# A change to a kernel

A Trainium2 kernel in raw Bass. Each change is traced through the code before it is run; then its result is given, and at the end why.

## The inputs

From the reference program:

~~~python
D_MODEL = 1024
BATCH = 1
SEQ = 1024
DEPTH = 1
ATT_HEADS = 6
ATT_HEAD_DIM = 64
ATT_WIDTH = ATT_HEADS * ATT_HEAD_DIM
IDX_HEADS = 4
IDX_DIM = 64
TOPK_MAX = 256
QBLOCK = 32
POOL_GROUPS = 4
POOL_GROUP_DIM = 64
POOL_WIDTH = POOL_GROUPS * POOL_GROUP_DIM
POOL_WINDOWS = (2, 4, 8, 16)
GLA_HEADS = 4
GLA_DK = 48
GLA_DV = 96
GLA_KEY_WIDTH = GLA_HEADS * GLA_DK
GLA_VAL_WIDTH = GLA_HEADS * GLA_DV
GLA_GATE_RANK = 16
GLA_TAU = 16.0
GLA_CHUNK = 64
MIX_WIDTH = ATT_WIDTH + POOL_WIDTH + GLA_VAL_WIDTH
EPS = 1e-6
IN_SPLITS = (
    ATT_WIDTH, ATT_WIDTH, ATT_WIDTH, ATT_WIDTH,
    IDX_HEADS * IDX_DIM, IDX_DIM, IDX_HEADS,
    POOL_WIDTH, POOL_WIDTH,
    GLA_KEY_WIDTH, GLA_KEY_WIDTH, GLA_VAL_WIDTH,
    GLA_GATE_RANK, GLA_VAL_WIDTH,
)
IN_WIDTH = sum(IN_SPLITS)
kernel_name = "hybrid_dsa_pool_gla_parallel"
_drawn_inputs = setup_inputs
def setup_inputs(seed: int = 0) -> dict:
    key = jax.random.key(seed)
    ks = jax.random.split(key, 12)
    f32 = jnp.float32
    x = jax.random.normal(ks[0], (BATCH, SEQ, D_MODEL), f32)
    norm_g = 1.0 + 0.05 * jax.random.normal(ks[1], (DEPTH, D_MODEL), f32)
    w_in = jax.random.normal(ks[2], (DEPTH, D_MODEL, IN_WIDTH), f32) * D_MODEL ** -0.5
    att_q_gain = 1.0 + 0.05 * jax.random.normal(ks[3], (DEPTH, ATT_HEAD_DIM), f32)
    att_k_gain = 1.0 + 0.05 * jax.random.normal(ks[4], (DEPTH, ATT_HEAD_DIM), f32)
    pool_w = jax.random.normal(ks[5], (DEPTH, POOL_GROUPS, POOL_GROUP_DIM, POOL_GROUP_DIM), f32) * POOL_GROUP_DIM ** -0.5
    pool_scale = 1.0 + 0.1 * jax.random.normal(ks[6], (DEPTH, POOL_WIDTH), f32)
    gla_w_gate = jax.random.normal(ks[7], (DEPTH, GLA_GATE_RANK, GLA_KEY_WIDTH), f32) * GLA_GATE_RANK ** -0.5
    gla_b_gate = 0.1 * jax.random.normal(ks[8], (DEPTH, GLA_KEY_WIDTH), f32)
    gla_out_gain = 1.0 + 0.05 * jax.random.normal(ks[9], (DEPTH, GLA_DV), f32)
    w_out = jax.random.normal(ks[10], (DEPTH, MIX_WIDTH, D_MODEL), f32) * MIX_WIDTH ** -0.5
    return {"x": x, "norm_g": norm_g, "w_in": w_in, "att_q_gain": att_q_gain,
            "att_k_gain": att_k_gain, "pool_w": pool_w, "pool_scale": pool_scale,
            "gla_w_gate": gla_w_gate, "gla_b_gate": gla_b_gate,
            "gla_out_gain": gla_out_gain, "w_out": w_out}
def setup_inputs(seed=0):
    import zlib
    import numpy as np
    out = dict(_drawn_inputs(seed))
    spreads = {}
    factors = {'att_q_gain': 8.0,
     'att_k_gain': 8.0,
     'gla_b_gate': 3.658,
     'gla_out_gain': 3.138,
     'pool_scale': 3.318}
    for name, (base, spread) in spreads.items():
        noise = np.random.default_rng([zlib.crc32(name.encode()), seed]).standard_normal(out[name].shape)
        drawn = base * np.exp(spread * noise) if base else spread * noise
        out[name] = __import__('jax').numpy.asarray(drawn.astype(out[name].dtype))
    for name, factor in factors.items():
        out[name] = (out[name] * factor).astype(out[name].dtype)
    return out
~~~

## The kernel

This version passes the check below. Parts that the changes do not touch are left out, as marked.

~~~python
from contextlib import ExitStack
import numpy as np
import concourse.bass as bass
from concourse import mybir
F32 = mybir.dt.float32
F32R = mybir.dt.float32r
BF16 = mybir.dt.bfloat16
U32 = mybir.dt.uint32
I32 = mybir.dt.int32
U8 = mybir.dt.uint8
ALU = mybir.AluOpType
ACT = mybir.ActivationFunctionType
AX = mybir.AxisListType
P = 128
S = 1024
D = 1024
T = S // P
K = D // P
EPS = 1e-6
HEADS, HD = 6, 64
PAIRS = HEADS // 2
IH, IDIM = 4, 64
TOPK = 256
T0 = TOPK // P
TS = T - T0
GH, GK, GV, RANK = 4, 48, 96, 16
GP = 64
TAU = 16.0
CH = 64
WB = 384
NEG = -3.0e38
NEGM = -1.0e30
IDXW = IH * IDIM + IDIM + IH + RANK
C0 = IDXW
CW = 3 * WB
A0 = C0 + CW
AW = 4 * WB
B0 = A0 + AW
BW = 512
WCOLS = B0 + 2 * WB
BLOCK_AT = [0] + [C0 + WB * i for i in range(3)] + [A0 + WB * i for i in range(6)]
BLOCK_W = [IDXW] + [WB] * 8 + [BW - WB]
NBLK = len(BLOCK_W)
NC_UNITS = 3 * T
MOFF = [P * t * (t + 1) // 2 for t in range(T + 1)]
SOFF = [MOFF[t] - MOFF[T0] for t in range(T + 1)]
PADL = 16
CI, CC, CTI, CTS, CON, CCH, CNT, CW1 = 0, 128, 256, 384, 512, 640, 642, 674
CONSTS = 676
class Chain:
    def __init__(self, engine, sem, after_loop_wait=None):
        self.engine, self.sem, self.n, self.off = engine, sem, 0, 0
        self.after_loop_wait = after_loop_wait
    def step(self, ins):
        ins.then_inc(self.sem, 1)
        self.n += 1
    def wait(self):
        self.engine.wait_ge(self.sem, self.off + self.n)
        if self.after_loop_wait and not isinstance(self.off, int):
            self.after_loop_wait(self.engine)
    def link(self, ins):
        self.step(ins)
        self.wait()
    def loop(self, i, stride):
        self.off, self.began, self.stride = i * stride, self.n, stride
    def end(self, rounds):
        assert self.n - self.began == self.stride, (self.n - self.began, self.stride)
        self.off = 0
        self.n += self.stride * (rounds - 1)
def program(nc, d):
    ctx = ExitStack()
    with ctx:
        def sb(name, shape, dt=F32):
            return ctx.enter_context(nc.sbuf_tensor(name, shape, dt))
        def sem(name):
            return ctx.enter_context(nc.semaphore(name))
# ... lines 77 to 116 left out
        def place(items):
            with ExitStack() as layer:
                at = 0
                for name, shape, dt, first in sorted(items, key=lambda x: x[3]):
                    assert first >= at, (name, first, at)
                    if first > at:
                        layer.enter_context(nc.sbuf_tensor(f"gap_{name}", [P, first - at], U8))
                    placed[name] = layer.enter_context(nc.sbuf_tensor(name, shape, dt))
                    size = int(np.prod(shape[1:])) * {F32: 4, F32R: 4, BF16: 2, U8: 1}[dt]
                    at = first + (size + 31) // 32 * 32
                    placed.setdefault("top", 0)
                    placed["top"] = max(placed["top"], at)
        SC, RL, EV, GL = 124 * kib, 141 * kib, 150 * kib, 156 * kib
        place([("hT_hi", [P, K, S], F32R, 0), ("hT_lo", [P, K, S], F32R, 32 * kib),
# ... lines 131 to 133 left out
               ("evac", [P, 4, WB], F32, EV),
               ("stage", [P, 2, 6, P], F32, GL), ("iqT", [P, IH, TS * P], F32R, GL + 6 * kib),
               ("ikT", [P, 2, S], F32R, GL + 18 * kib)])
        g = GL
        gla = []
        for name, shape, dt in (
                ("gin", [P, 2, CW], F32), ("ggs", [P, RANK], F32), ("ggT", [RANK + 1, P], F32), ("nl", [P, GH, GP], F32),
                ("sp_a", [P, GH, GK], F32), ("sp_r", [P, GH, GK], F32), ("eb", [P, GH, GK], F32),
                ("enb", [P, GH, GK], F32), ("ed", [P, GH, GK], F32), ("qs", [P, GH, GP], F32),
                ("ks", [P, GH, GP], F32), ("kd", [P, GH, GP], F32), ("qkT", [P, 2, 4, P], F32),
                ("kv", [P, 2, 2, 2, GV], F32), ("state", [P, 5, 2, GV], F32),
                ("att", [P, GH, P], F32), ("osb", [P, 2, GH, GV], F32), ("osq", [P, GH, GV], F32),
                ("yT", [P, 3, P], F32)):
            gla.append((name, shape, dt, g))
            g += int(np.prod(shape[1:])) * 4
        place(gla)
        place([("xT_raw", [P, 4, S], F32, SC), ("x_ring", [P, 2, D], F32, RL)])
        place([("uT", [P, 2, PADL + S], F32, SC), ("zT", [P, 2, S], F32, SC + 8320),
               ("win", [P, 2, PADL + S], F32, RL)])
        place([("rdiag", [P, T, P], F32, RL), ("rstdB", [P, S], F32, EV), ("wpd", [P, 2, P], F32, EV + 4 * kib)])
        place([("wo_hi", [P, K, 512], F32R, 0), ("wo_lo", [P, K, 512], F32R, 16 * kib),
               ("wo_raw", [P, 4, 512], F32, 32 * kib), ("mixA", [P, PAIRS, S], F32, 40 * kib),
               ("kT", [P, 2, 2, S], F32R, 56 * kib), ("v", [P, T, PAIRS * P], F32, 72 * kib),
               ("qT", [P, 2, S], F32R, 88 * kib), ("prob", [P, 3, S], F32, 96 * kib),
               ("oT_a", [P, S], F32, 108 * kib), ("gate", [P, T, PAIRS * P], F32, 112 * kib),
               ("mix_raw", [P, K - PAIRS, S], F32, 124 * kib), ("oT_b", [P, S], F32, 144 * kib),
               ("probT", [P, 2, T, P], F32, 148 * kib),
               ("raw_qk", [P, 2, T, P], F32, GL), ("sq", [P, 2, T, P], F32, GL + 8 * kib),
               ("qk_st", [P, 2, 2, T, P], F32, GL + 16 * kib)])
        place([("mix_hi", [P, K, S], F32R, 52 * kib), ("mix_lo", [P, K, S], F32R, 84 * kib),
               ("res", [P, 4, 512], F32, 116 * kib), ("outb", [P, 4, 512], F32, 148 * kib),
               ("wo_hi2", [P, K, 512], F32R, GL), ("wo_lo2", [P, K, 512], F32R, GL + 16 * kib)])
        v_ = placed
        hT_hi, hT_lo, w_hi, w_lo, w_raw = (v_[n] for n in ("hT_hi", "hT_lo", "w_hi", "w_lo", "w_raw"))
        scores, relus, evac, stage, iqT, ikT = (v_[n] for n in ("scores", "relus", "evac", "stage", "iqT", "ikT"))
        (gin, ggs, ggT, nl, sp_a, sp_r, eb, enb, ed, qs, ks, kd, qkT, kv, state, att, osb, osq, yT) = (
            v_[n[0]] for n in gla)
        xT_raw, x_ring, uT, zT, win, rdiag, rstdB, wpd = (
            v_[n] for n in ("xT_raw", "x_ring", "uT", "zT", "win", "rdiag", "rstdB", "wpd"))
        (wo_hi, wo_lo, wo_raw, mixA, qT, kT, prob, probT, v, gate, raw_qk, sq, qk_st, mix_hi, mix_lo, res,
         outb, mix_raw, wo_hi2, wo_lo2) = (v_[n] for n in (
             "wo_hi", "wo_lo", "wo_raw", "mixA", "qT", "kT", "prob", "probT", "v", "gate", "raw_qk", "sq",
             "qk_st", "mix_hi", "mix_lo", "res", "outb", "mix_raw", "wo_hi2", "wo_lo2"))
        oT = [v_["oT_a"], v_["oT_b"]]
        relu_flat = relus[:, :, :].rearrange("p a n -> p (a n)")
        seen = relu_flat.bitcast(U8)
        whole = ctx.enter_context(nc.sbuf_tensor("region", [P, v_["top"]], U8))
        del whole
        pA = ctx.enter_context(nc.psum_tensor("pA", [P, 2, 512], F32))
        pB = ctx.enter_context(nc.psum_tensor("pB", [P, 2, 512], F32))
        p4, p5, p6, p7 = (ctx.enter_context(nc.psum_tensor(f"p{i}", [P, 512], F32)) for i in range(4, 8))
        bank = [pA[:, 0, :], pA[:, 1, :], pB[:, 0, :], pB[:, 1, :], p4[:, :], p5[:, :], p6[:, :], p7[:, :]]
        proj_c = nc.dram_tensor("proj_c", [S, CW], F32).ap()
        proj_a = nc.dram_tensor("proj_a", [S, AW], F32).ap()
        pool_d = nc.dram_tensor("pool_d", [2, P, S], F32).ap()
        gla_d = nc.dram_tensor("gla_d", [3, P, P + S], F32).ap()
        const_in = sem("const_in")
        xT_in = [sem(f"xT_in{i}") for i in range(4)]
        x_in = [sem(f"x_in{i}") for i in range(2)]
        w_in = [sem(f"w_in{k}") for k in range(K)]
        hT_ready, w_ready = sem("hT_ready"), sem("w_ready")
        x_squared, rstd_ready = sem("x_squared"), sem("rstd_ready")
        idx_made, idx_staged, idx_turned, idx_kept = (
            sem("idx_made"), sem("idx_staged"), sem("idx_turned"), sem("idx_kept"))
        dots_made, dots_relu, dots_added = sem("dots_made"), sem("dots_relu"), sem("dots_added")
        proj_made, proj_kept = sem("proj_made"), sem("proj_kept")
        spilled = [sem(f"spilled{i}") for i in range(4)]
        mask_ready = sem("mask_ready")
        dve_done, act_done, pool_done = sem("dve_done"), sem("act_done"), sem("pool_done")
        gin_in = [sem(f"gin_in{i}") for i in range(2)]
        ggs_ready = sem("ggs_ready")
        ggT_made, z_made, sums_made, qkT_made, att_made, o_made, y_turned = (
            sem(n) for n in ("ggT_made", "z_made", "sums_made", "qkT_made", "att_made", "o_made", "y_turned"))
        ggT_kept, sp_kept, exps_kept, qkT_kept, att_kept, o_kept, y_kept = (
            sem(n) for n in ("ggT_kept", "sp_kept", "exps_kept", "qkT_kept", "att_kept", "o_kept", "y_kept"))
        nl_done, scaled_done, state_done, masked_done, y_done = (
            sem(n) for n in ("nl_done", "scaled_done", "state_done", "masked_done", "y_done"))
        kv_kept, y_out, gla_clear = sem("kv_kept"), sem("y_out"), sem("gla_clear")
        rdiag_ready, rstdB_made, rstdB_ready = sem("rdiag_ready"), sem("rstdB_made"), sem("rstdB_ready")
        wpd_clear, wpd_in = sem("wpd_clear"), sem("wpd_in")
        pf_made, pf_kept, silu_done = sem("pf_made"), sem("pf_kept"), sem("silu_done")
        pooled_done, yb_made, yb_done, yb_out = sem("pooled_done"), sem("yb_made"), sem("yb_done"), sem("yb_out")
        qk_in, v_in, z_in = sem("qk_in"), sem("v_in"), sem("z_in")
        qk_squared, qk_summed, qk_split = sem("qk_squared"), sem("qk_summed"), sem("qk_split")
        qk_normed = sem("qk_normed")
        turned, kept_act, kept_dve, swapped = sem("turned"), sem("kept_act"), sem("kept_dve"), [sem(f"swapped{i}") for i in range(2)]
        logits_made, logits_read, max_ready, prob_done = (
            sem(n) for n in ("logits_made", "logits_read", "max_ready", "prob_done"))
        pv_made, pv_kept, gate_silu, gate_done, mixA_done = (
            sem(n) for n in ("pv_made", "pv_kept", "gate_silu", "gate_done", "mixA_done"))
        passed = sem("passed")
        wo_in = [sem(f"wo_in{i}") for i in range(4)]
        wo_ready = sem("wo_ready")
        mix_in = sem("mix_in")
        mixhi_ready, mixlo_ready, out_made, out_added = (
            sem("mixhi_ready"), sem("mixlo_ready"), sem("out_made"), sem("out_added"))
        res_in = [sem(f"res_in{i}") for i in range(4)]
        out_out = [sem(f"out_out{i}") for i in range(4)]
        block = ctx.enter_context(nc.Block())
        SMALL = 8 * 16
        NU = NC_UNITS + 4 * T
        NDOT = TS * IH
        NBK = NU // 4 * 16
        OUT_ORDER = [3, 4, 5, 6, 7, 0, 1, 2]
        OUT_TILES = [0, 1, 2, 3, 6, 4, 5, 7]
        YB_BANK = [1, 3, 6, 7]
        def flat(ap):
            return ap.rearrange("p a n -> p (a n)")
        def tiles(t0, n=1):
            return slice(t0 * P, (t0 + n) * P)
        def idx_kept_after(t):
            return t + 1 if t < T0 else T0 + 2 * (t + 1 - T0)
        def groups(t):
            return [range(a, min(a + 4, t + 1)) for a in range(0, t + 1, 4)]
        STEPS = HEADS * T
        TILE_ORDER = list(range(T))
        def tile_of(s):
            return TILE_ORDER[s % T]
        QK_ROUND = 10
        head_group, prob_group, gate_group, plan = {}, {}, {}, []
        group_no = 0
        for i in range(-1, STEPS + 4):
            todo = []
            if i == -1:
                todo += [("head", (0, n)) for n in range(4)]
            elif i // T + 1 < HEADS and 3 <= i % T < 7:
                todo.append(("head", (i // T + 1, i % T - 3)))
            if i > 3 and (i - 3) % (2 * T) == 0:
                todo += [("gate", ((i - 3) // (2 * T) - 1, n)) for n in range(2)]
            if 2 <= i < STEPS + 2:
                todo += [("prob", (i - 2, tuple(grp))) for grp in groups(tile_of(i - 2))]
            for kind, what in todo:
                {"head": head_group, "prob": prob_group, "gate": gate_group}[kind][what] = group_no + todo.index((kind, what))
            plan.append([(group_no + n, kind, what) for n, (kind, what) in enumerate(todo)])
            group_no += len(todo)
        by_act = [False] * group_no
        for todo in plan:
            for no, kind, what in todo:
                by_act[no] = kind != "gate" and no % 2 == 0
        def wait_kept(engine, no):
            engine.wait_ge(kept_act if by_act[no] else kept_dve, sum(a == by_act[no] for a in by_act[:no + 1]))
        def group_bank(no):
            return bank[(4, 5, 7)[no % 3]]
        def last_prob_group(s):
            return max(no for (step, _), no in prob_group.items() if step == s)
        def alone(engine):
            engine.sem_inc(passed, 1)
        @block.sync
        def _(sp):
            def load_w(n_at, width, k):
                return sp.dma_start(w_raw[:, k, 0:width], d["w"][k * P:(k + 1) * P, n_at:n_at + width])
            sp.dma_start(norm_g[:, :], d["norm_g"]).then_inc(const_in, 16)
            for k in range(K):
                if k >= 4:
                    sp.wait_ge(hT_ready, k - 3)
                sp.dma_start(xT_raw[:, k % 4, :], d["xT"][k * P:(k + 1) * P, :]).then_inc(xT_in[k % 4], 16)
                load_w(0, BLOCK_W[0], k).then_inc(w_in[k], 16)
            for name, dst in (("const", const[:, :]), ("qgain", qgain[:, :]), ("kgain", kgain[:, :]),
                              ("gain_o", gain_o[:, :]), ("pscale", pscale[:, :]),
                              ("w_gate", wg[0:RANK, :]), ("b_gate", wg[RANK:RANK + 1, :])):
                sp.dma_start(dst, d[name]).then_inc(const_in, 16)
            for t in range(T):
                if t >= 2:
                    sp.wait_ge(x_squared, t - 1)
                sp.dma_start(x_ring[:, t % 2, :], d["x"][tiles(t), :]).then_inc(x_in[t % 2], 16)
                sp.wait_ge(w_ready, t + 1)
                load_w(BLOCK_AT[1], WB, t).then_inc(w_in[t], 16)
            for k in range(K):
                sp.wait_ge(w_ready, K + k + 1)
                load_w(BLOCK_AT[2], WB, k).then_inc(w_in[k], 16)
            for n in range(1, 4):
                for t in range(T):
                    u = (n - 1) * T + t
                    sp.wait_ge(proj_kept, u + 1)
                    sp.dma_start(proj_c[tiles(t), (n - 1) * WB:n * WB], evac[:, u % 4, :]).then_inc(spilled[u % 4], 16)
                    sp.wait_ge(w_ready, K * (n + 1) + t + 1)
                    load_w(BLOCK_AT[n + 2], WB, t).then_inc(w_in[t], 16)
            for i in range(4):
                sp.wait_ge(spilled[i], NC_UNITS // 4 * 16)
            with sp.Fori(0, 2) as it:
                for b in range(2):
                    blk = it * 2 + b
                    for j in range(2):
                        sp.wait_ge(y_done, it * 4 + (2 * b + j) + 1)
                        sp.dma_start(gin[:, j, :], proj_c[bass.ds((blk * 2 + j) * P, P), :]).then_inc(gin_in[j], 16)
                    for t in range(T):
                        sp.wait_ge(proj_kept, it * 16 + (NC_UNITS + 8 * b + t + 1))
                        sp.dma_start(proj_a[tiles(t), bass.ds(blk * WB, WB)], evac[:, t % 4, :]).then_inc(spilled[t % 4], 16)
                        sp.wait_ge(w_ready, it * 16 + (K * (5 + b) + t + 1))
                        sp.dma_start(w_raw[:, t, :], d["w"][t * P:(t + 1) * P, bass.ds(blk * WB + (A0 + 2 * WB), WB)]).then_inc(w_in[t], 16)
                        if t in (0, 7):
                            j = t // 7
                            sp.wait_ge(y_kept, it * 4 + (2 * b + j + 2))
                            alone(sp)
                            sp.dma_start(gla_d[:, :, bass.ds((blk * 2 + j) * P, P)].rearrange("c p n -> p c n"),
                                         yT[:, :, :]).then_inc(y_out, 16)
            for i in range(4):
                sp.wait_ge(spilled[i], NBK)
            sp.wait_ge(y_kept, T + 2)
            sp.dma_start(gla_d[:, :, S:S + P].rearrange("c p n -> p c n"), yT[:, :, :]).then_inc(y_out, 16)
            sp.wait_ge(y_out, (T + 2) * 16)
            for w in range(2):
                sp.dma_start(raw_qk[:, w, :, :], proj_a[:, w * WB:w * WB + P].rearrange("(t p) n -> p t n", p=P)).then_inc(qk_in, 16)
            sp.wait_ge(wpd_clear, 1)
            for grp in range(4):
                o = HD * (grp % 2)
                sp.dma_start(wpd[o:o + HD, grp // 2, o:o + HD], d["pool_w"][grp]).then_inc(wpd_in, 16)
            def load_qk(p):
                for w in range(2):
                    sp.dma_start(raw_qk[:, w, :, :], proj_a[:, w * WB + p * P:w * WB + p * P + P].rearrange("(t p) n -> p t n", p=P)).then_inc(qk_in, 16)
            sp.wait_ge(qk_normed, 1)
            load_qk(1)
            sp.wait_ge(pf_made, 6)
            sp.wait_ge(w_ready, NBLK * K)
            sp.dma_start(gate[:, :, :], proj_a[:, 3 * WB:4 * WB].rearrange("(t p) n -> p t n", p=P)).then_inc(z_in, 16)
            def load_wo(n):
                k, half = n % K, n // K
                if n >= 4:
                    sp.wait_ge(wo_ready, n - 3)
                sp.dma_start(wo_raw[:, n % 4, :], d["w_out"][OUT_ORDER[k] * P:(OUT_ORDER[k] + 1) * P,
                                                            512 * half:512 * half + 512]).then_inc(wo_in[n % 4], 16)
            def swap(h):
                for half in range(2):
                    wait_kept(sp, head_group[h, 1 + 2 * half])
                    cols = slice(512 * half, 512 * half + 512)
                    for a, b in ((0, HD), (HD, 0)):
                        sp.dma_start(kT[a:a + HD, h % 2, 1, cols].bitcast(F32), kT[b:b + HD, h % 2, 0, cols].bitcast(F32)).then_inc(swapped[half], 16)
            swap(0)
            sp.wait_ge(pf_made, 8)
            sp.dma_start(v[:, :, :], proj_a[:, 2 * WB:3 * WB].rearrange("(t p) n -> p t n", p=P)).then_inc(v_in, 16)
            for n in range(4):
                load_wo(n)
            for u in range(4):
                sp.wait_ge(yb_done, u + 1)
                sp.dma_start(pool_d[u // 2, :, 512 * (u % 2):512 * (u % 2) + 512], zT[:, u // 2, 512 * (u % 2):512 * (u % 2) + 512]).then_inc(yb_out, 16)
            swap(1)
# ... lines 370 to 373 left out
            for h in range(2, HEADS):
                swap(h)
                if h == 2:
                    sp.wait_ge(yb_out, 4 * 16)
                    for n in range(K - PAIRS):
                        sp.dma_start(mix_raw[:, n, :], pool_d[n] if n < 2 else gla_d[n - 2, :, P:]).then_inc(mix_in, 16)
                if h == 3:
                    for n in range(8, 12):
# ... lines 382 to 385 left out
            def out_at(u):
                return (tiles(OUT_TILES[u]), slice(0, 512)) if u < T else (tiles(u - T), slice(512, 1024))
            for u in range(4):
                sp.dma_start(res[:, u, :], d["x"][out_at(u)]).then_inc(res_in[u], 16)
# ... lines 390 to 397 left out
        def _(pe):
            def project(out, t, buf, width, first_k=0, last_k=K, ready=None):
                for k in range(first_k, last_k):
                    if ready is not None:
                        pe.wait_ge(w_ready, ready + k + 1)
                    for n, (a, w) in enumerate(((hT_hi, w_hi), (hT_hi, w_lo), (hT_lo, w_hi))):
                        last = nc.tensor.matmul(out, a[:, k, tiles(t)], w[:, buf, k, 0:width],
                                                start=(k == 0 and n == 0), stop=(k == K - 1 and n == 2))
                return last
# ... lines 407 to 414 left out
            for t in range(T):
# ... lines 416 to 420 left out
                for m in range(2):
                    last = nc.tensor.transpose(bank[t if t < T0 else t - T0][:, m * P:(m + 1) * P], stage[:, t % 2, 4 + m, :], ident)
                last.then_inc(idx_turned, 1)
            pe.wait_ge(idx_kept, idx_kept_after(T - 1))
            def dots(n):
                t, h = T0 + n // IH, n % IH
                width = (t + 1) * P
                if n >= 2:
                    pe.wait_ge(dots_relu, n - 1)
                dst = (pA, pB)[n % 2]
                for c in range(0, width, 512):
                    w = min(512, width - c)
                    for m in range(2):
                        last = nc.tensor.matmul(dst[:, c // 512, 0:w], iqT[:, h, (t - T0) * P:(t - T0 + 1) * P],
                                                ikT[:, m, c:c + w], start=(m == 0), stop=(m == 1))
                last.then_inc(dots_made, 1)
            for n in range(1, 4):
                for t in range(T):
# ... lines 439 to 442 left out
                    if u >= 2:
                        pe.wait_ge(proj_kept, u - 1)
                    project(bank[4 + u % 2][:, 0:WB], t, n % 2, WB, ready=n * K if t == 0 else None).then_inc(proj_made, 1)
            pe.wait_ge(dots_relu, NDOT)
            pe.wait_ge(gla_clear, 1)
# ... lines 448 to 494 left out
                    if j == 0:
                        pe.wait_ge(kv_kept, i + 2)
                    for h in (0, 2, 1, 3):
                        p, hh = h // 2, h % 2
                        rows = slice(GP * hh, GP * hh + GK)
                        cols = slice(GV * p, GV * p + GV)
                        o_bank = bank[3 * (1 + hh)]
                        nc.tensor.matmul(o_bank[:, cols], att[:, h, :], gin[:, j, WB + GV * h:WB + GV * h + GV],
                                         start=True, stop=False, skip_group_check=True)
                        for c in range(2):
                            last = nc.tensor.matmul(o_bank[CH * c:CH * c + CH, cols], qkT[rows, j, p, CH * c:CH * c + CH],
                                                    state[rows, 2 * j + c, p, :], start=False, stop=(c == 1), skip_group_check=True)
                    last.then_inc(o_made, 1)
                if stage_no == 7:
                    pe.wait_ge(y_done, i + 3)
                    for c in range(3):
                        last = nc.tensor.transpose(bank[3 * j][:, c * P:(c + 1) * P], flat(osb[:, j, :, :])[:, c * P:(c + 1) * P], ident)
                    last.then_inc(y_turned, 1)
            with pe.Fori(0, 2) as it:
                for b in range(2):
                    for t in range(T):
                        pe.wait_ge(proj_kept, it * 16 + (NC_UNITS + 8 * b + t - 1))
                        project(bank[4 + t % 2][:, 0:WB], t, b, WB, ready=it * 16 + K * (4 + b) if t == 0 else None).then_inc(proj_made, 1)
                        if t == 0:
                            gla(7, it * 4 + (2 * b - 1), 1, None)
                        if t < 6:
                            gla(t + 1, it * 4 + 2 * b, 0, it * 2 + b)
                        if 0 < t < 7:
                            gla(t, it * 4 + (2 * b + 1), 1, it * 2 + b)
                        if t == 7:
                            gla(7, it * 4 + 2 * b, 0, None)
            for u in range(8):
                m, half = u // 2, u % 2
                if u == 1:
                    gla(7, T - 1, 1, None)
                    pe.wait_ge(rdiag_ready, 1)
                    pe.wait_ge(y_kept, T + 1)
                    for c in range(2):
                        last = nc.tensor.matmul(pA[:, c, :], ones, flat(rdiag[:, 4 * c:4 * c + 4, :]), start=True, stop=True)
                    last.then_inc(rstdB_made, 1)
                if u == 6:
                    pe.wait_ge(w_ready, 10 * K)
                if u < 2:
                    pe.wait_ge(proj_kept, NU)
                else:
                    pe.wait_ge(pf_kept, u - 1)
                buf, col = (0, m * P) if m < 3 else (1, 0)
                for k in range(K):
                    if u == 0:
                        pe.wait_ge(w_ready, 8 * K + k + 1)
                    for n, (w, a) in enumerate(((w_hi, hT_hi), (w_hi, hT_lo), (w_lo, hT_hi))):
                        last = nc.tensor.matmul(bank[4 + u % 2], w[:, buf, k, col:col + P], a[:, k, 512 * half:512 * half + 512],
                                                start=(k == 0 and n == 0), stop=(k == K - 1 and n == 2))
                last.then_inc(pf_made, 1)
            def turn(no, kind, what):
                if no >= 3:
                    wait_kept(pe, no - 3)
                if kind == "head":
                    (h, n), w = what, what[1] % 2
                    sources = [qk_st[:, w, h % 2, 4 * (n // 2) + i, :] for i in range(4)]
                    if n == 0:
                        pe.wait_ge(qk_split, h + 1)
                elif kind == "prob":
                    sources = [prob[:, what[0] % 3, kt * P:(kt + 1) * P] for kt in what[1]]
                    pe.wait_ge(prob_done, what[0] + 1)
                else:
                    p, n = what
                    sources = [gate[:, 4 * n + i, p * P:(p + 1) * P] for i in range(4)]
                    pe.wait_ge(gate_done, p + 1)
                for n, src in enumerate(sources):
                    last = nc.tensor.transpose(group_bank(no)[:, n * P:(n + 1) * P], src, ident)
                last.then_inc(turned, 1)
            def logits(s):
                h, t = s // T, tile_of(s)
                if s >= 2:
                    pe.wait_ge(logits_read, s - 1)
                for half in range(2):
                    if s % T != min(n for n in range(T) if TILE_ORDER[n] // 4 >= half):
                        continue
                    wait_kept(pe, head_group[h, 2 * half])
                    wait_kept(pe, head_group[h, 2 * half + 1])
                    pe.wait_ge(swapped[half], 32 * (h + 1))
                width = (t + 1) * P
                dst = (pA, pB)[s % 2]
                for c in range(0, width, 512):
                    w = min(512, width - c)
                    for m in range(2):
                        last = nc.tensor.matmul(dst[:, c // 512, 0:w], qT[:, h % 2, tiles(t)], kT[:, h % 2, m, c:c + w],
                                                start=(m == 0), stop=(m == 1))
                last.then_inc(logits_made, 1)
            def pv(s):
                h, t = s // T, tile_of(s)
                if s == 0:
                    pe.wait_ge(v_in, 16)
                if s >= 1:
                    pe.wait_ge(pv_kept, s)
                for grp in groups(t):
                    wait_kept(pe, prob_group[s, tuple(grp)])
                rows = slice(HD * (h % 2), HD * (h % 2) + HD)
                for kt in range(t + 1):
                    last = nc.tensor.matmul(bank[6][rows, 0:P], v[:, kt, HD * h:HD * h + HD],
                                            probT[:, s % 2, kt, :], start=(kt == 0), stop=(kt == t))
                last.then_inc(pv_made, 1)
            pe.wait_ge(pf_kept, 8)
            for group in plan[0]:
                turn(*group)
            pe.wait_ge(wpd_in, 4 * 16)
            for u in range(4):
                m, half = u // 2, u % 2
                pe.wait_ge(pooled_done, m + 1)
                if u == 3:
                    wait_kept(pe, 2)
                nc.tensor.matmul(bank[YB_BANK[u]], wpd[:, m, :], uT[:, m, PADL + 512 * half:PADL + 512 * half + 512],
                                 start=True, stop=True).then_inc(yb_made, 1)
            for i in range(STEPS + 3):
                if i < STEPS:
                    logits(i)
                if i == 2:
                    pe.wait_ge(yb_done, 4)
                for group in plan[i + 1]:
                    turn(*group)
                if i >= 3:
                    pv(i - 3)
            def out(t, k, w_hi_, w_lo_):
                for n, (a, w) in enumerate(((mix_hi, w_hi_), (mix_hi, w_lo_), (mix_lo, w_hi_))):
                    last = nc.tensor.matmul(bank[t], a[:, k, tiles(t)], w[:, k, :],
                                            start=(k == 0 and n == 0), stop=(k == K - 1 and n == 2))
                return last
            for k in range(K):
                pe.wait_ge(wo_ready, k + 1)
                pe.wait_ge(mixhi_ready, k + 1)
                pe.wait_ge(mixlo_ready, k + 1)
                for t in OUT_TILES:
                    if k == 0 and t == 0:
                        pe.wait_ge(logits_read, STEPS)
                    if k == 0 and t == 6:
                        for group in plan[STEPS + 4]:
                            turn(*group)
                        pe.wait_ge(pv_kept, STEPS)
                    if k == 0 and t in (4, 5, 7):
                        for no in range(group_no - 3, group_no):
                            if (4, 5, 7)[no % 3] == t:
                                wait_kept(pe, no)
                    last = out(t, k, wo_hi, wo_lo)
                    if k == K - 1:
                        last.then_inc(out_made, 1)
            for t in range(T):
                if t == 0:
                    pe.wait_ge(wo_ready, 2 * K)
                pe.wait_ge(out_added, OUT_TILES.index(t) + 1)
                for k in range(K):
                    last = out(t, k, wo_hi2, wo_lo2)
                last.then_inc(out_made, 1)
        @block.scalar
        def _(act):
            own = Chain(act, act_done)
            for t in range(T):
                act.wait_ge(x_in[t % 2], 16 * (t // 2 + 1))
                nc.scalar.activation(x_ring[:, t % 2, :], x_ring[:, t % 2, :], ACT.Square,
                                     accum_out=ssx[:, t:t + 1]).then_inc(x_squared, 1)
            for s, n in ((y_kept, 1), (y_out, 16)):
                act.sem_inc(s, n)
            for t in range(T):
                act.wait_ge(idx_turned, t + 1)
                if t >= T0:
                    nc.scalar.activation(iqT[:, :, (t - T0) * P:(t - T0 + 1) * P],
                                         bank[t].rearrange("p (h n) -> p h n", h=IH), ACT.Copy).then_inc(idx_kept, 1)
                nc.scalar.activation(ikT[:, :, tiles(t)],
                                     bank[t if t < T0 else t - T0][:, 0:2 * P].rearrange("p (m n) -> p m n", m=2),
                                     ACT.Copy).then_inc(idx_kept, 1)
            def relu(n):
                t = T0 + n // IH
                act.wait_ge(dots_made, n + 1)
                if n >= 2:
                    act.wait_ge(dots_added, n - 1)
                src = flat((pA, pB)[n % 2][:, :, :])
                nc.scalar.activation(relus[:, n % 2, 0:(t + 1) * P], src[:, 0:(t + 1) * P], ACT.Relu).then_inc(dots_relu, 1)
            def keep(u_off, u, t, func, spills):
                act.wait_ge(proj_made, u_off + (u + 1))
                if spills is not None:
                    act.wait_ge(spilled[u % 4], spills)
                nc.scalar.activation(evac[:, u % 4, :], bank[4 + u % 2][:, 0:WB], func,
                                     scale=rstd[:, t:t + 1]).then_inc(proj_kept, 1)
            for n in range(1, 4):
                for t in range(T):
                    u = (n - 1) * T + t
                    if n == 1 and t < TS:
                        for h in range(IH):
                            relu(t * IH + h)
                    keep(0, u, t, ACT.Silu if n == 3 else ACT.Copy, 16 * (u // 4) if u >= 4 else None)
            act.wait_ge(gla_clear, 1)
            def turn_in(i, tile_at):
                nc.scalar.activation(ggs[:, :], gg[:, bass.ds(tile_at, 1), :].rearrange("p a n -> p (a n)"), ACT.Copy).then_inc(ggs_ready, 1)
            def gla(stage_no, i, j):
                if stage_no == 1:
                    act.wait_ge(ggT_made, i + 1)
                    nc.scalar.activation(ggT[0:RANK, :], bank[0][0:RANK, 0:P], ACT.Copy).then_inc(ggT_kept, 1)
                if stage_no == 2:
                    act.wait_ge(z_made, i + 1)
                    z = bank[1][:, 0:GH * GK].rearrange("p (h n) -> p h n", h=GH)
                    nc.scalar.activation(sp_r[:, :, :], z, ACT.Relu, scale=-1.0)
                    own.link(nc.scalar.activation(sp_a[:, :, :], z, ACT.Abs))
                    own.link(nc.scalar.activation(sp_a[:, :, :], sp_a[:, :, :], ACT.Exp, scale=-1.0))
                    nc.scalar.activation(sp_a[:, :, :], sp_a[:, :, :], ACT.Ln, bias=1.0).then_inc(sp_kept, 1)
                if stage_no == 3:
                    act.wait_ge(sums_made, i + 1)
                    upto = bank[2][:, 0:256].rearrange("p (h n) -> p h n", h=GH)[:, :, 0:GK]
                    after = bank[2][:, 256:512].rearrange("p (h n) -> p h n", h=GH)[:, :, 0:GK]
                    nc.scalar.activation(eb[:, :, :], upto, ACT.Exp, scale=-1.0 / TAU)
                    nc.scalar.activation(enb[:, :, :], upto, ACT.Exp, scale=1.0 / TAU)
                    nc.scalar.activation(ed[:, :, :], after, ACT.Exp, scale=-1.0 / TAU)
                    nc.scalar.activation(gdec[:, :], bank[0][:, 0:4], ACT.Exp, scale=-1.0 / TAU).then_inc(exps_kept, 1)
                if stage_no == 4:
                    act.wait_ge(qkT_made, i + 1)
                    src = bank[3].rearrange("p (a n) -> p a n", a=4)
                    nc.scalar.activation(qkT[:, j, 0:2, :], src[:, 0:2, :], ACT.Copy, scale=float(GK) ** -0.5)
                    nc.scalar.activation(qkT[:, j, 2:4, :], src[:, 2:4, :], ACT.Copy).then_inc(qkT_kept, 1)
                    for c in range(2):
                        last = nc.scalar.activation(flat(kv[:, j, c, :, :]), bank[6 + c][:, 0:2 * GV], ACT.Copy)
                    last.then_inc(kv_kept, 1)
                if stage_no == 5:
                    act.wait_ge(att_made, i + 1)
                    for hh in range(2):
                        dst = att[:, :, :].rearrange("p (a b) n -> p b a n", b=2)[:, hh]
                        src = bank[2 - hh][:, 0:2 * P].rearrange("p (a n) -> p a n", a=2)
                        for c in range(2):
                            r = slice(CH * c, CH * c + CH)
                            last = nc.scalar.activation(dst[r, :, r], src[r, :, r], ACT.Copy)
                    last.then_inc(att_kept, 1)
                if stage_no == 6:
                    act.wait_ge(o_made, i + 1)
                    for h in range(GH):
                        nc.scalar.activation(osq[:, h, :], bank[3 * (1 + h % 2)][:, GV * (h // 2):GV * (h // 2) + GV], ACT.Square,
                                             accum_out=gss[:, j, h:h + 1])
# ... lines 729 to 760 left out
            def squares(p):
                act.wait_ge(qk_in, p * 32 + 32)
                for w in range(2):
                    last = nc.scalar.activation(flat(sq[:, w, :, :]), flat(raw_qk[:, w, :, :]), ACT.Square)
                last.then_inc(qk_squared, 1)
            def mix_high(k):
                c = OUT_ORDER[k]
                if c >= PAIRS:
                    act.wait_ge(mix_in, 16 * (K - PAIRS))
                if k == 1:
                    act.wait_ge(pv_made, STEPS)
                if c < PAIRS:
                    act.wait_ge(mixA_done, c + 1)
                src = mix_raw[:, k, :] if c >= PAIRS else mixA[:, c, :]
                nc.scalar.activation(mix_hi[:, k, :], src, ACT.Copy).then_inc(mixhi_ready, 1)
            squares(0)
# ... lines 777 to 783 left out
            def keep_groups(i):
                for no, kind, what in plan[i + 1]:
                    if by_act[no]:
                        act.wait_ge(turned, no + 1)
                        if kind == "head":
                            (h, n) = what
                            dst = (kT[:, h % 2, 0, :] if n % 2 else qT[:, h % 2, :])[:, 512 * (n // 2):512 * (n // 2) + 512]
                        else:
                            s, grp = what
                            dst = flat(probT[:, s % 2, grp[0]:grp[-1] + 1, :])
# ... lines 794 to 823 left out
        def _(dve):
# ... lines 825 to 849 left out
            for n in range(NDOT):
# ... lines 851 to 854 left out
                if h == 0:
                    vec.tensor_scalar(sc, relus[:, n % 2, 0:(t + 1) * P], wgt, None, ALU.mult).then_inc(dots_added, 1)
                else:
                    dve.wait_ge(dots_added, n)
                    vec.scalar_tensor_tensor(out=sc, in0=relus[:, n % 2, 0:(t + 1) * P], scalar=wgt, in1=sc,
# ... lines 860 to 865 left out
            def count(thresholds, op, dst):
                for t in range(T0, T):
                    at = thresholds if isinstance(thresholds, float) else thresholds[:, t - T0:t - T0 + 1]
                    last = vec.tensor_scalar(out=seen[:, SOFF[t]:SOFF[t + 1]], in0=scores[:, SOFF[t]:SOFF[t + 1]], scalar1=at,
                                             scalar2=None, op0=op, op1=ALU.add, accum_out=dst[:, t - T0:t - T0 + 1])
                link(last)
# ... lines 872 to 886 left out
            for t in range(T0, T):
# ... lines 888 to 890 left out
                link(vec.tensor_scalar(eq, sc, thr[:, at], None, ALU.is_equal))
                link(vec.tensor_tensor_scan(out=upto, data0=eq, data1=eq, initial=0.0, op0=ALU.add, op1=ALU.max))
                link(vec.scalar_tensor_tensor(out=eq, in0=upto, scalar=need[:, at], in1=eq, op0=ALU.is_le, op1=ALU.mult))
                link(vec.scalar_tensor_tensor(out=upto, in0=sc, scalar=thr[:, at], in1=eq, op0=ALU.is_gt, op1=ALU.add))
# ... lines 895 to 906 left out
            def keep(u):
                dve.wait_ge(pf_made, u + 1)
                m, half = u // 2, u % 2
                cols = slice(512 * half, 512 * half + 512)
                dst = uT[:, m, PADL + 512 * half:PADL + 512 * half + 512] if m < 2 else zT[:, m - 2, cols]
                vec.tensor_tensor(dst, bank[4 + u % 2], rstdB[:, cols], ALU.mult).then_inc(pf_kept, 1)
            def add_shifted(dst, src, shift, rows):
                link(vec.tensor_tensor(dst[rows, shift:PADL + S], src[rows, shift:PADL + S], src[rows, 0:PADL + S - shift], ALU.add))
            def pool(m):
# ... lines 916 to 919 left out
                if m == 0:
                    add_shifted(b, a, 2, high)
                else:
                    add_shifted(b, a, 2, both)
                    add_shifted(a, b, 4, both)
# ... lines 925 to 932 left out
            def sums(p):
                dve.wait_ge(qk_squared, p + 1)
                vec.tensor_reduce(ssq[:, :], sq[:, :, :, :].rearrange("p w t (h n) -> p (w t h) n", h=2), axis=AX.X,
                                  op=ALU.add).then_inc(qk_summed, 1)
# ... lines 937 to 947 left out
            def keep_groups(i):
                for no, kind, what in plan[i + 1]:
# ... lines 950 to 961 left out
                    if kind == "head":
                        (h, n) = what
                        dst = (kT[:, h % 2, 0, :] if n % 2 else qT[:, h % 2, :])[:, 512 * (n // 2):512 * (n // 2) + 512]
                    else:
                        s, grp = what
                        dst = flat(probT[:, s % 2, grp[0]:grp[-1] + 1, :])
# ... lines 968 to 971 left out
            for u in range(4):
# ... lines 973 to 975 left out
                z = zT[:, m, 512 * half:512 * half + 512]
                vec.scalar_tensor_tensor(out=z, in0=bank[YB_BANK[u]], scalar=pscale[:, m:m + 1], in1=z, op0=ALU.mult, op1=ALU.mult).then_inc(yb_done, 1)
            def mix_low(k):
                c = OUT_ORDER[k]
                dve.wait_ge(mixhi_ready, k + 1)
                src = mix_raw[:, k, :] if c >= PAIRS else mixA[:, c, :]
                vec.tensor_tensor(mix_lo[:, k, :], src, mix_hi[:, k, :].bitcast(F32), ALU.subtract).then_inc(mixlo_ready, 1)
            g_all = gate[:, :, :].rearrange("p t (h n) -> p t h n", n=HD)
            for i in range(STEPS + 4):
                if i < STEPS:
# ... lines 986 to 990 left out
                    vec.tensor_tensor_reduce(out=prob[:, i % 3, 0:width], in0=flat((pA, pB)[i % 2][:, :, :])[:, 0:width],
                                             in1=mask[:, MOFF[t]:MOFF[t + 1]], scale=1.0, scalar=NEG, op0=ALU.add, op1=ALU.max,
                                             accum_out=mx[:, i % 3:i % 3 + 1]).then_inc(logits_read, 1)
                    dve.wait_ge(logits_read, i + 1)
# ... lines 995 to 1009 left out
            for u in range(2 * T):
                dve.wait_ge(out_made, u + 1)
                dve.wait_ge(res_in[u % 4], 16 * (u // 4 + 1))
                if u >= 4:
                    dve.wait_ge(out_out[u % 4], 16 * (u // 4))
                vec.tensor_tensor(outb[:, u % 4, :], bank[OUT_TILES[u] if u < T else u - T], res[:, u % 4, :], ALU.add).then_inc(out_added, 1)
        @block.gpsimd
        def _(pool):
# ... lines 1018 to 1020 left out
            def split_w(buf, k, width, arrived):
                pool.wait_ge(w_in[k], arrived)
                if not isinstance(arrived, int):
                    alone(pool)
                link(gp.tensor_scalar(w_hi[:, buf, k, 0:width], w_raw[:, k, 0:width], 1.0, 1.0, ALU.mult, ALU.mult))
                gp.tensor_tensor(w_lo[:, buf, k, 0:width], w_raw[:, k, 0:width], w_hi[:, buf, k, 0:width].bitcast(F32),
                                 ALU.subtract).then_inc(w_ready, 1)
# ... lines 1028 to 1119 left out
            def split_qk(h):
                if h >= 2:
                    pool.wait_ge(turned, head_group[h - 2, 3] + 1)
                for w in range(2):
                    st = qk_st[:, w, h % 2, :, :]
                    src = sq[:, w, :, HD * (h % 2):HD * (h % 2) + HD]
                    link(gp.tensor_scalar(st[:, :, 0:HD].bitcast(F32R), src, 1.0, 1.0, ALU.mult, ALU.mult))
                    last = gp.tensor_tensor(st[:, :, HD:P], src, st[:, :, 0:HD], ALU.subtract)
                last.then_inc(qk_split, 1)
            def split_wo(n, hi, lo):
                pool.wait_ge(wo_in[n % 4], 16 * (n // 4 + 1))
                k = n % K
                link(gp.tensor_scalar(hi[:, k, :], wo_raw[:, n % 4, :], 1.0, 1.0, ALU.mult, ALU.mult))
                gp.tensor_tensor(lo[:, k, :], wo_raw[:, n % 4, :], hi[:, k, :].bitcast(F32), ALU.subtract).then_inc(wo_ready, 1)
# ... lines 1134 to 1149 left out
def kernel(x, norm_g, w_in, att_q_gain, att_k_gain, pool_w, pool_scale, gla_w_gate, gla_b_gate,
# ... lines 1151 to 1153 left out
    def cols(a, b):
        return np.asarray(w_in)[0][:, a:b]
    def rows(a, n):
        return np.ascontiguousarray(np.broadcast_to(np.asarray(a).reshape(1, n), (P, n)))
# ... lines 1158 to 1188 left out
    d = {n: nc.dram_tensor(f"in_{n}", a.shape, F32, kind="ExternalInput").ap() for n, a in arrays.items()}
    d["out"] = nc.dram_tensor("out_dram", (S, D), F32, kind="ExternalOutput").ap()
# ... lines 1191 to 1194 left out
~~~

## The check

Each version is built for the chip and then run in the instruction-level simulator with its race detector on. The run must end, and the outputs must be finite and agree with the reference within bounds. A version can fail by a data race, a semaphore race, a deadlock, NaN or inf, wrong values, a read of memory that it has not written, or a refusal by the build. The simulator fills memory that was never written with NaN and refuses most reads of bytes that still belong to an earlier tile. The race detector takes semaphore waits and drains, with what follows from them, as order. Queue order serves between TensorE's matmuls and transposes, except in the row-tile case below; on another engine it does not order a compute instruction's write after an earlier compute instruction's read, whatever the distance. It also counts as data races, when nothing orders them, two engines on one PSUM bank and 32-partition quadrant, reads included; two matmuls from different row tiles of one tiling mode into one bank and quadrant; and two Pool instructions in which different Q7 cores both read or both write the same 16 partitions, the cores being counted from each operand's start partition. A wait on an engine's compute instruction covers its earlier compute instructions. Most reads of SBUF or PSUM bytes last written under another tensor's name are refused, padding included.

## Change 1, to the kernel above

~~~diff
--- before.py
+++ after.py
@@ -246,7 +246,7 @@
         def groups(t):
             return [range(a, min(a + 4, t + 1)) for a in range(0, t + 1, 4)]
         STEPS = HEADS * T
-        TILE_ORDER = list(range(T))
+        TILE_ORDER = [0, 7, 1, 6, 2, 5, 3, 4]
         def tile_of(s):
             return TILE_ORDER[s % T]
         QK_ROUND = 10
~~~

### Trace

1. The diff has one hunk. `TILE_ORDER` goes from 0..7 in order to `[0, 7, 1, 6, 2, 5, 3, 4]`. Directly or through `tile_of` it reaches the logits widths (`pA`, `pB`, banks 0-3), the first step that waits for each half of `qT`/`kT`, `groups(tile_of(..))` and thus the group numbers on banks 4, 5 and 7, the widths of `prob` and `probT`, and the number of bank 6 products. No buffer, shape or semaphore is added.

2. Half waits in `logits`: is the second half of `kT` waited for early enough? `min(n for n in range(T) if TILE_ORDER[n] // 4 >= half)` gives n=0 for half 0 and n=1 for half 1. At s=1 (h=0, t=7, width 1024) PE waits for `head_group[0, 2]`, `head_group[0, 3]` and `swapped[1] >= 32`. `swap(0)` needs only groups 1 and 3 of `plan[0]`, already turned. For a later head, at s=9, its four groups were turned at i=3..6. The waits move with the order, so this closes.

3. Group numbering: a head still has four one-group tiles and four two-group tiles, 12 prob groups. The largest entry is now i=19: s=17 is tile 7, so the entry is head, gate, gate, prob, prob. The fifth turn waits for the kept mark of the first gate group (`no - 3`), whose transpose is already issued. That gate needs pair 0, whose last product pv(15) was issued at i=18. The keeping of those products lies in left-out lines, so no finding rests here.

4. `probT[:, s % 2]`: the transposes of step s come at i=s+2, after pv(s-2) at i=s+1 on PE. TensorE matmuls complete in program order, so `turned` covers the old read. `last_prob_group` takes a maximum over the rebuilt table, so it moves too.

5. PSUM at the first trips. In the old order, s=0..3 are tiles 0..3, widths 128..512, so `for c in range(0, width, 512)` has one trip and only banks 0 and 2 are written. Bank 1 is first met at s=4 and bank 3 at s=5. In the new order, s=0 writes bank 0, and s=1 has width 1024, c=0 and c=512, `dst = pB`, so `dst[:, 0]` is bank 2 and `dst[:, 1]` is bank 3.

6. Who else holds bank 3 then? `YB_BANK = [1, 3, 6, 7]`: just before the step loop, PE issues `nc.tensor.matmul(bank[YB_BANK[u]], wpd[:, m, :], ...)` with u=1 into bank 3, all 128 partitions. The Vector engine reads it by `vec.scalar_tensor_tensor(out=z, in0=bank[YB_BANK[u]], ...).then_inc(yb_done, 1)`. Logits(1) must therefore follow `yb_done >= 2`.

7. Does PE wait for that? The only PE wait on it is `if i == 2: pe.wait_ge(yb_done, 4)`, and inside the trip it stands after `logits(i)`. Logits(0), logits(1) and logits(2) all precede it. `plan[1]` and `plan[2]` (i=0, 1) hold no groups: heads start at i%T=3 and prob at i=2. The `logits_read` wait is guarded by `if s >= 2`. For the old order, the wait at i=2 stood before the first use of banks 1 and 3.

8. Could the new half wait at s=1 bring the order in by another way? It waits for groups 2 and 3 and for the swap. Group 2 is kept by ScalarE (even number) and group 3 by the Vector engine. A wait on group 3 would cover the yb read only if that keep came after it. Nothing printed between the yb loop and `for i in range(STEPS + 4)` calls `keep_groups(-1)`: only the `mix_low` definition and `g_all` stand there. The call thus belongs before the loop, in the left-out lines 968 to 971, so group 3's mark precedes the yb reads. The swap DMAs depend on groups 1 and 3 only, and SP waits on `yb_done` after `swap(0)`. No path leads from the u=1 read to logits(1).

9. Consequence: PE may write bank 3 while the Vector engine is still to read, or is reading, the pooled product there. The Trainium skill's PSUM page says two engines on one bank and quadrant at once raise a collision, and that the hardware neither arbitrates nor stalls. The queue order of PE orders the two matmuls, not the other engine's read.

10. Remaining places: s=2 is tile 1 in bank 0 and waits for `logits_read >= 1`. Bank 1 is first met at s=6 (tile 3 is width 512, so bank 0 only) or at s=4 and later even steps; even steps of head 0 are tiles 0, 1, 2, 3, so bank 1 is met late. The tail waits for `logits_read` at STEPS and for the last three groups by number, independent of the order.

11. Forecast: the missing order between the u=1 yb read of bank 3 and logits(1) holds on every schedule as a missing edge, and comes before any value is compared. Values may be spoiled as well, but the detector would meet the unordered pair first.

Verdict before the run: it fails with a data race (chance of passing: 6 in 100).

### Result

The version failed with a data race.

~~~text
PsumBankConflict: PSUM bank conflict (core 0): PE WRITE(pB) and the earlier DVE READ(pB) both use PSUM bank 3, partitions 0-31, and nothing orders them: the earlier instruction is DVE instruction #495 and engine PE is only synchronized with DVE instructions through #493.
Prior Instruction I-5407 : DVE TensorScalarPtr wait:S[silu_done]>=2 out=[dt.float32@zT_set+512:[[2048, 128], [1, 512]]] in=[dt.float32@pB_set+512:[[1024, 128], [1, 512]], dt.float32@pscale_set:[[2, 128], [1, 1]], dt.float32@zT_set+512:[[2048, 128], [1, 512]]] op0=AluOpType.mult reverse0=False op1=AluOpType.mult reverse1=False apply_transpose=False is_tensor_scalar_addr=False is_scalar_tensor_tensor=True is_tensor_tensor_scan=False negate_second_output=False  update:S[yb_done]++1
Current Instruction I-2666 :  PE Matmult out=[dt.float32@pB_set+512:[[1024, 128], [1, 512]]] in=[dt.float32r@kT_set+512:[[4096, 128], [1, 512]], dt.float32r@qT_set+896:[[2048, 128], [1, 128]]] start_tensor_calc=True stop_tensor_calc=False tile_size=(128, 128) tile_position=(0, 0) 
~~~

## Trying a fix

Steps 5 to 7 found this fault. DVE #495 is the u=1 read of bank 3 (`zT` offset 512, `yb_done`); PE's write is logits(1), tile 7 at `qT` offset 896, in `pB` offset 512. PE is ordered only through #493. The `yb_done` wait must precede logits(1).

~~~diff
--- before.py
+++ after.py
@@ -608,8 +608,8 @@
                                  start=True, stop=True).then_inc(yb_made, 1)
             for i in range(STEPS + 3):
+                if i == 1:
+                    pe.wait_ge(yb_done, 4)
                 if i < STEPS:
                     logits(i)
-                if i == 2:
-                    pe.wait_ge(yb_done, 4)
                 for group in plan[i + 1]:
                     turn(*group)
~~~

The count of 4 now comes before logits(1), so all pooled reads of banks 1, 3, 6 and 7 precede any reuse; logits(0) touches only bank 0. All four `yb_made` products are issued before the loop and the Vector engine finishes its yb loop before its steps, so no wait cycle is visible. The remaining risk is a second fault in left-out keep lines, likeliest around the five groups at i=19. Chance of passing: 86 in 100.

The patched version passed the check.

The passing run confirms that a `yb_done` count of 4 before logits(1) closes the race, and it shows no second fault at i=19 or elsewhere; the patched version was not run on a chip. The patch cures the fault and keeps the new `TILE_ORDER`. Logits(1) itself needs only a count of 2, so its overlap with the pooled reads of banks 6 and 7 is given up. The forecast's risk in the keep lines was a guess at left-out lines.

## Why change 1 failed

The deciding rule comes from the check and the Trainium skill's PSUM page: two engines on one bank and quadrant need an order. Before the change the early tiles were narrow: logits(0) to logits(2) stayed in banks 0 and 2, and logits first wrote bank 3 at s=5, after the wait at i=2.

A chip could be harmed too, if the two accesses overlap in time: colliding readers mostly get wrong data.

The trace in hindsight. Steps 5 to 7 decided it.

Step 10 is false in "Bank 1 is first met at s=6" and "so bank 1 is met late". Even steps are tiles 0, 1, 2, 3 in every head, since T is 8, so their widths stay at or below 512 and logits never write bank 1 under the new order.

Step 3 is loose in "The largest entry is now i=19": i=35 also holds five groups (head, two gates, two prob groups for s=33).

Step 8 inferred from left-out lines where the Vector engine keeps group 3. The failing run settles what matters: no path orders the read before logits(1). Step 3 left the keeping of the products open; the patched version passed with no race reported there.

To carry over. When a step order changes so that a wide tile comes early, list each PSUM bank that the first steps now write and check that the waits on that bank's previous readers stand before the write; a wait placed after the call may have sufficed only because early tiles were narrow.
